# Two-layer network: chunked delta-rule recurrence with gated MLP, then sink attention

A Trainium2 kernel in Tile, and a series of changes to it. Each change is traced through the code, then its result is given.

Layer 0 handles eight units `un`, two halves for each of four head pairs, and every unit passes through `front`, `solve`, `prep`, `scan` and `post`; layer 1 is an attention layer. The stages are Python generators that `drive` resumes by priority and by a modelled clock, and the order in which they are resumed is the order in which their instructions are traced. Counters such as `solved`, `wdone`, `prepped` and `scanned` hold a generator back until another has traced what it needs, and Tile adds the semaphores between the traced accesses. `solve` builds a triangular inverse in the one shared tile `Z`, `prep` multiplies by it on TensorE to form each chunk's hop matrix, and `scan` carries the state through the chunks of 64 steps. The tiles `AR`, `SV`, `BR` and `PA` of even units come from pool `u0` and those of odd units from `u1`; `wo0_thread` closes `u0` and `rsol` and opens `woB` in their place.

## The inputs

The reference program's inputs, by name, type and shape:

~~~text
x: float32 [1, 1024, 1024]
c: float32 [1, 1024]
ada_w: float32 [2, 1024, 3072]
ada_b: float32 [2, 3072]
norm_g: float32 [2, 1024]
e_w_in: float32 [1, 1024, 3712]
e_mu: float32 [1, 1664]
e_w0: float32 [1, 512]
e_w_up: float32 [1, 64, 512]
e_a0: float32 [1, 512]
e_a_up: float32 [1, 64, 512]
e_k_k: float32 [1, 512]
e_k_a: float32 [1, 512]
e_r_k: float32 [1, 8, 64]
e_lnx_g: float32 [1, 512]
e_lnx_b: float32 [1, 512]
e_sg_ln_g: float32 [1, 512]
e_sg_ln_b: float32 [1, 512]
e_sg_w: float32 [1, 8, 128, 128]
e_sg_b: float32 [1, 8, 128]
e_w_out: float32 [1, 1024, 1024]
o_w_in: float32 [1, 1024, 2304]
o_sinks: float32 [1, 16]
o_w_out: float32 [1, 1024, 1024]
final_g: float32 [1024]
~~~

## The kernel

This version passes the check below. Parts that the changes do not touch are left out, as marked.

~~~python
import math
from contextlib import ExitStack
import numpy as np
import concourse.bacc as _bacc
import concourse.bass as bass
import concourse.tile as tile
from concourse import mybir
from concourse._compat import with_exitstack
F32 = mybir.dt.float32
F32R = mybir.dt.float32r
BF16 = mybir.dt.bfloat16
AF = mybir.ActivationFunctionType
ALU = mybir.AluOpType
AX = mybir.AxisListType
PSUM = bass.MemoryType.PSUM
DRAM = bass.MemoryType.DRAM
P = 128
D = 1024
T = 1024
KC = 8
HT = 512
NB = 8
KAPPA = 0.5 * math.exp(-0.5)
NORM_EPS = 1e-6
LNX_EPS = 64e-5
GMLP_EPS = 1e-5
BIG = 1e30
ZF = 0
COLS = {}
# ... lines 30 to 36 left out
NPAR = _n
CONSTS = {}
# ... lines 39 to 45 left out
NCON = _n
# ... lines 47 to 49 left out
LAT = {"debt": 0.7, "share": 0.4, "p1": 2.31, "uw": 3.0, "mq": 4.0, "f0": 0.5, "sv0": 4.0, "wo": 2.31, "x1": 6.0, "yf": 7.85, "fetch": 3.85, "unit_norm": 12.0, "c81": 4.0, "qt1": 1.5, "bkt": 1.0, "qt2": 20.0, "qt3": 1.65, "qt4": 1.77, "qt5": 1.2, "qt6": 1.0, "yn": 12.0, "gm_tail1": 1.0, "gm_tail2": 12.0, "lnb": 1.0, "do_ada1": 5.25, "pick1": 0.5, "hop": 1.3, "ada": 8.0}
def _consts():
    c = np.zeros((P, NCON), np.float32)
    def put(name, a):
        c[:, CONSTS[name]:CONSTS[name] + a.shape[1]] = a
# ... lines 55 to 79 left out
def tile_kernel(ctx, tc, x, cons, par, rows, ada, ada0, ew, wup, sgw, sgb, ewo, ow, owo, out, dbg=None):
# ... lines 81 to 85 left out
    def behind(op, other):
        tc.add_manual_dep(op.ins, other.name, mybir.DependencyInfo(mybir.DependencyClass.NoSync, mybir.DependencyReason.DATA), reason="paced")
    def paced(*ops):
        for op in ops:
            behind(op, last[0])
    def cost(lhsT, rhs):
        n = math.prod(rhs.shape[1:])
        m = math.prod(lhsT.shape[1:])
        if rhs.dtype == F32R:
            return max(n if n >= 256 else 4 * n, m) / 2400.0
        return max(4 * n, 2 * m, 60) / 2400.0
    def mm(out, lhsT, rhs, **kw):
        clock[0] += cost(lhsT, rhs)
        last[0] = nc.tensor.matmul(out, lhsT=lhsT, rhs=rhs, **kw).ins
    def transpose(out, in_, ident):
        clock[0] += 512 / 2400.0
        return nc.tensor.transpose(out, in_, ident)
    V = nc.vector
    S = nc.scalar
    G = nc.gpsimd
    cp = ctx.enter_context(tc.tile_pool(name="cp", bufs=1))
    wp = ctx.enter_context(tc.tile_pool(name="wp", bufs=2))
    dp = ctx.enter_context(tc.tile_pool(name="dp", bufs=1, space=DRAM))
    pp = ctx.enter_context(tc.tile_pool(name="pp", bufs=2, space=PSUM))
    pes = ExitStack()
    ps = pes.enter_context(tc.tile_pool(name="ps", bufs=2, space=PSUM, reuse_waits="tile"))
    def pproj(name):
        return pp.tile([P, HT], F32, name=name, tag="proj", bufs=2)
    def pm(name):
        return ps.tile([P, HT], F32, name=name, tag="m", bufs=2)
    def pg(name):
        return ps.tile([P, HT], F32, name=name, tag="g", bufs=1)
    def psc(name):
        return ps.tile([P, HT], F32, name=name, tag="sc", bufs=1)
    def pM():
        return ps.tile([P, HT], F32, name="pM", tag="M", bufs=1)
    con = cp.tile([P, NC0], F32, name="con")
    nc.scalar.dma_start(out=con, in_=cons[:, 0:NC0])
    prm = cp.tile([P, NPAR], F32, name="prm")
    nc.scalar.dma_start(out=prm, in_=par)
    def PC(name, i):
        return prm[:, COLS[name] + i:COLS[name] + i + 1]
# ... lines 128 to 131 left out
    nhalf = cp.tile([P, 16], F32, name="nhalf")
    G.memset(nhalf, -0.5)
    ones = cp.tile([P, 1], F32, name="ones")
    G.memset(ones, 1.0)
    der = cp.tile([P, 64], F32, name="der")
# ... lines 137 to 152 left out
    cond = cp.tile([P, 8], F32, name="cond")
    cth = cp.tile([P, 8], F32, name="cth")
# ... lines 155 to 157 left out
    scol = cp.tile([P, 16], F32, name="scol")
    bcol = cp.tile([P, 16], F32, name="bcol")
# ... lines 160 to 170 left out
    def rms_scale(xt, pool, pf):
        st = pool.tile([P, 4], F32, name="st", tag="st", bufs=4)
# ... lines 173 to 178 left out
    def h_block(layer, xn, h, c0, pool, pf, bufs, tag):
        hi, lo = h[c0 // HT]
        sl = slice(c0 % HT, c0 % HT + P)
        for g in range(2):
            gs = slice(g * 4, g * 4 + 4)
            hf = pool.tile([P, 4, P], F32, name="hf", tag=tag, bufs=bufs)
# ... lines 185 to 193 left out
    def wfetch(src):
        raws = [wp.tile([P, 4, P], F32, name="wraw", tag="wraw", bufs=3) for g in range(2)]
        for g in range(2):
            d = nc.sync.dma_start(out=raws[g], in_=src[:, g * 4:g * 4 + 4, :])
            if clock[0] < 100.0:
                behind(d, start_dma[0])
        return raws
    def wsplit(raws, pace=True, E=G):
        hi = wp.tile([P, KC, P], F32R, name="whi", tag="whi", bufs=2)
        lo = wp.tile([P, KC, P], F32R, name="wlo", tag="wlo", bufs=2)
        for g in range(2):
            gs = slice(g * 4, g * 4 + 4)
            a = S.activation(hi[:, gs, :], raws[g], AF.Copy)
            b = E.tensor_tensor(out=lo[:, gs, :], in0=raws[g], in1=hi[:, gs, :].bitcast(F32), op=ALU.subtract)
            if pace:
                paced(a, b)
        return hi, lo
    def wload(src):
        return wsplit(wfetch(src), False)
    def proj(w, h, half):
# ... lines 214 to 220 left out
        return pt
    def gproj(w, half, hs=None):
        whi, wlo = w
        hhi, hlo = (hs or h)[half]
        pt = pproj("pproj")
        for k in range(KC):
            mm(pt, lhsT=whi[:, k, :], rhs=hhi[:, k, :], start=(k == 0), stop=False)
            yield 0.0
            mm(pt, lhsT=whi[:, k, :], rhs=hlo[:, k, :], start=False, stop=False)
            yield 0.0
            mm(pt, lhsT=wlo[:, k, :], rhs=hhi[:, k, :], start=False, stop=(k == KC - 1))
            yield 0.0
        return pt
    hp = ctx.enter_context(tc.tile_pool(name="hp", bufs=1, reuse_waits="tile"))
    def new_hh(half):
        return tuple(hp.tile([P, KC, HT], F32R, name=n, tag=n + str(half)) for n in ("hi", "lo"))
    def new_h():
        return [new_hh(half) for half in range(2)]
    h = new_h()
    rfs = ExitStack()
    rt = rfs.enter_context(tc.tile_pool(name="rt", bufs=1, side="right", reuse_waits="tile"))
    BOOST = 1000000
    carry = cp.tile([P, 13], F32, name="carry")
    smask = rt.tile([P, HT], BF16, name="smask")
    G.memset(smask, 1.0)
    G.memset(smask[:, 0:HT:64], 0.0)
    wupt = rt.tile([P, 512], F32, name="wupt", tag="wupt", bufs=1)
    nc.scalar.dma_start(out=wupt, in_=wup)
    lora = rt.tile([P, T], F32, name="lora", tag="lora", bufs=1)
    oblr = rt.tile([P, P], F32R, name="oblr")
    S.activation(oblr, oblk, AF.Copy)
    def shifted(n, half, pt, dst):
        S.activation(dst, pt, AF.Copy, scale=ommu[:, n:n + 1])
        V.scalar_tensor_tensor(out=dst[:, 1:HT], in0=pt[:, 0:HT - 1], scalar=PC("mu", n), in1=dst[:, 1:HT], op0=ALU.mult, op1=ALU.add)
        if half == 0:
            S.activation(carry[:, n:n + 1], pt[:, HT - 1:HT], AF.Copy, scale=PC("mu", n))
        else:
            V.tensor_tensor(out=dst[:, 0:1], in0=dst[:, 0:1], in1=carry[:, n:n + 1], op=ALU.add)
    ks = {}
    def lora_evac(half, pt):
        sl = slice(half * HT, (half + 1) * HT)
        shifted(12, half, pt, lora[:, sl])
        S.activation(lora[0:64, sl], lora[0:64, sl], AF.Tanh)
    def krv_evac(n, j):
        def f(half, pt):
            t = rt.tile([P, HT], F32, name="krv", tag="krv", bufs=6)
            shifted(n, half, pt, t)
            ks.setdefault(2 * j + half, []).append(t)
        return f
    FIRST = ((12, lora_evac), (4, krv_evac(4, 0)), (0, krv_evac(0, 0)), (8, krv_evac(8, 0)))
    les = ExitStack()
    u1 = les.enter_context(tc.tile_pool(name="u1", bufs=1, reuse_waits="tile"))
    lp = les.enter_context(tc.tile_pool(name="lp", bufs=1, reuse_waits="tile"))
    ws = [[wp.tile([P, KC, P], F32R, name="w" + n, tag="w" + n, bufs=2) for n in ("hi", "lo")] for i in range(2)]
    ws += [[u1.tile([P, KC, P], F32R, name="w", tag=t, bufs=1) for t in ts] for ts in (("SV", "AR"), ("PA", "BR"))]
    with tc.tile_pool(name="st0", bufs=1, side="right", reuse_waits="tile") as sp, tc.manual_schedule(engines={nc.tensor.engine}):
        def xnorm(b):
            xt = sp.tile([P, D], F32, name="x0", tag="x", bufs=4)
# ... lines 279 to 286 left out
        xT = sp.tile([P, KC, HT], F32, name="xT")
# ... lines 288 to 295 left out
        def wpiece(i, g):
            gs = slice(g * 4, g * 4 + 4)
            raw = rt.tile([P, 4, P], F32, name="wr", tag="krv", bufs=6)
            tc.keep_in_program_order(nc.sync.dma_start(out=raw, in_=ew[FIRST[i][0]][:, gs, :]))
            S.activation(ws[i][0][:, gs, :], raw, AF.Copy)
            G.tensor_tensor(out=ws[i][1][:, gs, :], in0=raw, in1=ws[i][0][:, gs, :].bitcast(F32), op=ALU.subtract)
        def ada_first(q):
            acc = sp.tile([P, 4, P], F32, name="acc", tag="acc", bufs=2)
            for g in range(4):
                raw = sp.tile([P, 2, 4, P], F32, name="adaraw", tag="adaraw", bufs=4)
# ... lines 306 to 318 left out
            def col(name):
                return prm[:, COLS[name] + 2 * q:COLS[name] + 2 * q + 2]
# ... lines 321 to 323 left out
        def hsplit(k, half, hf, E):
            hi, lo = h[half]
            S.activation(hi[:, k, :], hf, AF.Copy)
            E.tensor_tensor(out=lo[:, k, :], in0=hf, in1=hi[:, k, :].bitcast(F32), op=ALU.subtract)
        def hbuild(k, E):
            hf = sp.tile([P, HT], F32, name="hf", tag="hf", bufs=2)
            V.tensor_scalar(out=hf, in0=xT[:, k, :], scalar1=scol[:, k:k + 1], scalar2=bcol[:, k:k + 1], op0=ALU.mult, op1=ALU.add)
            hsplit(k, 0, hf, E)
        def hlate(k, A, E):
# ... lines 333 to 335 left out
            hf = lp.tile([P, HT], F32, name="hf", tag="tp", bufs=2)
# ... lines 337 to 341 left out
        pts = [pproj("p0"), pproj("p1"), pM(), ps.tile([P, HT], F32, name="py", tag="y", bufs=1)]
        def first(k):
            for i in range(4):
                whi, wlo = ws[i]
                mm(pts[i], lhsT=whi[:, k, :], rhs=h[0][0][:, k, :], start=(k == 0), stop=False)
                mm(pts[i], lhsT=whi[:, k, :], rhs=h[0][1][:, k, :], start=False, stop=False)
                mm(pts[i], lhsT=wlo[:, k, :], rhs=h[0][0][:, k, :], start=False, stop=(k == KC - 1))
# ... lines 349 to 389 left out
    y0d = dp.tile([P, KC, T], F32, name="y0d")
    gated = dp.tile([2, D], F32, name="gated")
    gls = ExitStack()
    gl = gls.enter_context(tc.tile_pool(name="gl", bufs=1, reuse_waits="tile"))
    res = ExitStack()
    u0 = res.enter_context(tc.tile_pool(name="u0", bufs=1, side="right", reuse_waits="tile"))
    rsol = res.enter_context(tc.tile_pool(name="rsol", bufs=1, side="right", reuse_waits="tile"))
    rcon = rsol.tile([P, NC1 - NC0], F32, name="rcon")
    nc.scalar.dma_start(out=rcon, in_=cons[:, NC0:NC1])
    def RC(name, w):
        return rcon[:, CONSTS[name] - NC0:CONSTS[name] - NC0 + w]
    Z = rsol.tile([P, 8, P], F32, name="Z")
    G.memset(Z, 0.0)
    Sst = lp.tile([P, 64], F32, name="Sst")
    i2 = lp.tile([P, 64], F32, name="i2")
    G.tensor_tensor(out=i2, in0=ident[:, 0:64], in1=ident[:, 64:128], op=ALU.add)
    rows2 = (slice(0, 64), slice(64, 128))
    def utile(u, shape, name):
        return (u1 if u % 2 else u0).tile(shape, F32, name=name, tag=name, bufs=1)
    def tmp(nm, tag="t", bufs=5):
        return (lp if tag == "tp" else rt).tile([P, HT], F32, name=nm, tag=tag, bufs=bufs)
    def norm_scale(pt, sq, scale, eps, op0, op1, nm, pool):
        S.activation(sq, pt, AF.Square)
        st = pool.tile([P, 8], F32, name="ns" + nm, tag="ns" + nm, bufs=2)
        V.tensor_reduce(out=st, in_=sq.rearrange("p (a b) -> p a b", b=64), axis=AX.X, op=ALU.add)
        V.tensor_scalar(out=st, in0=st, scalar1=scale, scalar2=eps, op0=op0, op1=op1)
        iv = pool.tile([P, 8], F32, name="ni" + nm, tag="ni" + nm, bufs=2)
        G.tensor_tensor(out=iv, in0=st, in1=nhalf[:, 0:8], op=ALU.pow)
        V.tensor_tensor(out=sq.rearrange("p (a b) -> p a b", b=64), in0=pt.rearrange("p (a b) -> p a b", b=64), in1=iv.unsqueeze(2).to_broadcast([P, 8, 64]), op=ALU.mult)
    def front(un):
        j, half = un // 2, un % 2
        kS, rS, vS = ks.pop(un)
        ls = slice(half * HT, (half + 1) * HT)
        cj = slice(j * P, (j + 1) * P)
        def c8(a):
            return a.rearrange("p (c t) -> p c t", t=64)
        kkn = tmp("kkn")
        S.activation(kkn, kS, AF.Copy, scale=PC("kk", j))
        pw = pm("lw")
        mm(pw, lhsT=wupt[0:64, cj], rhs=lora[0:64, ls], start=True, stop=True)
        th = tmp("th")
        S.activation(th, pw, AF.Tanh, bias=w0h[:, j:j + 1], scale=0.5)
        pa = pm("la")
        mm(pa, lhsT=wupt[64:128, cj], rhs=lora[64:128, ls], start=True, stop=True)
        tha = tmp("tha")
        S.activation(tha, pa, AF.Tanh, bias=a0h[:, j:j + 1], scale=0.5)
        S.activation(th, th, AF.Identity, bias=1.0)
        L = tmp("L")
# ... lines 438 to 444 left out
        S.activation(E2, L, AF.Exp, scale=KAPPA)
        pt = pm("kt")
        for b in range(4):
            transpose(pt[:, b * P:(b + 1) * P], kkn[:, b * P:(b + 1) * P], ident)
# ... lines 449 to 458 left out
        BK = rsol.tile([P, 8, P], F32, name="BK", tag="BK", bufs=1)
# ... lines 460 to 468 left out
        qh = [rt.tile([P, HT], F32R, name="qh", tag="t", bufs=5) for n in range(2)]
# ... lines 470 to 473 left out
        AR = utile(un, [P, 2, 8, 64], "AR")
# ... lines 475 to 478 left out
        dC = lp.tile([P, 8], F32, name="dC", tag="dC", bufs=3)
# ... lines 480 to 483 left out
        SV = utile(un, [P, 8, 2, 64], "SV")
# ... lines 485 to 493 left out
        BR = utile(un, [P, 8, 2, 2, 64], "BR")
# ... lines 495 to 500 left out
        PA = utile(un, [P, 8, 2, 64], "PA")
        pt = pm("an")
        for i in range(4):
            transpose(pt[:, i * P:(i + 1) * P], AR[:, 0, 2 * i:2 * i + 2, :], ident)
        p4 = pt.rearrange("p (i e k) -> p i e k", i=4, e=2)
        for e in range(2):
            for cp in range(2):
                S.activation(PA[rows2[e], cp:8:2, 1, :], p4[rows2[cp], :, e, :], AF.Copy)
        us[un].update(SV=SV, BR=BR, PA=PA)
        scannable[0] = un + 1
        pq = pm("bon")
        for n in range(2):
            mm(pq, lhsT=oblr, rhs=qh[n], start=n == 0, stop=n == 1)
        yield lambda: posted[0] >= un - 1
        bv = lp.tile([P, HT], F32, name="bv", tag="bv", bufs=2)
        V.tensor_tensor(out=bv, in0=pq, in1=vS, op=ALU.mult)
        us[un].update(bv=bv)
    def solve(un):
        AR, BK = us[un]["AR"], us[un].pop("BK")
        yield LAT["sv0"]
        yield lambda: scannable[0] > un
        SV, BR, PA = (us[un][k] for k in ("SV", "BR", "PA"))
        AV = rsol.tile([P, 8, 64], F32, name="AV", tag="AV", bufs=1)
        def qt(nm, shape=(16, 16)):
            return rsol.tile([P, *shape], F32, name=nm, tag="q", bufs=5)
        Dg = qt("Dg")
        Dgv = Dg.rearrange("p (b c) t -> p c b t", b=2)
        N21 = rsol.tile([P, 8, 32], F32, name="N21", tag="N21", bufs=1)
        mr4 = RC("mr", 64).unsqueeze(1).to_broadcast([P, 4, 64])
        ma4 = RC("ma", 64).unsqueeze(1).to_broadcast([P, 4, 64])
        for g in range(2):
            cg = slice(g * 4, g * 4 + 4)
            pts = [pm("A"), pM()]
            for i in range(4):
                c = g * 4 + i
                for hd in range(2):
                    hs = rows2[hd]
                    mm(pts[hd][:, i * P:(i + 1) * P], lhsT=BK[hs, c, :], rhs=AR[hs, :, c, :], start=True, stop=True)
            for hd in range(2):
                os = rows2[1 - hd]
                p4 = pts[hd].rearrange("p (c t) -> p c t", t=P)
                V.tensor_tensor(out=BR[:, cg, hd, 1, :], in0=p4[:, :, 64:128], in1=mr4, op=ALU.mult)
                V.tensor_tensor(out=AV[os, cg, :], in0=p4[os, :, 0:64], in1=ma4[os], op=ALU.mult)
                b0 = hd * 64
                for qd in range(2):
                    rows = slice(b0 + qd * 32, b0 + qd * 32 + 32)
                    ac = qd * 32
                    S.activation(Dgv[rows, cg, :, :], p4[rows, :, ac:ac + 32].rearrange("p c (b t) -> p c b t", b=2), AF.Copy)
                S.activation(N21[b0:b0 + 32, cg, :], p4[b0:b0 + 32, :, 32:64], AF.Copy)
            yield LAT["qt1"]
        solving[0] = un + 1
        LN = rsol.tile([P, 16, 32], F32, name="LN", tag="LN", bufs=1)
        V.transpose(LN, Dg.rearrange("p x t -> p t x").unsqueeze(2).to_broadcast([P, 16, 2, 16]))
        LT = rsol.tile([P, 16, 8], F32, name="LT", tag="LT", bufs=1)
        S.activation(LT.rearrange("p a b -> p (a b)"), RC("lt16", 128), AF.Copy)
        m01 = RC("m01", 2)
        Lf = qt("Lf")
        V.tensor_scalar(out=Lf, in0=LN[:, :, 0:16], scalar1=m01[:, 0:1], scalar2=None, op0=ALU.mult)
        V.scalar_tensor_tensor(out=Lf, in0=LN[:, :, 16:32], scalar=m01[:, 1:2], in1=Lf, op0=ALU.mult, op1=ALU.add)
        V.memset(Lf.rearrange("p a b -> p (a b)")[:, 0:256:17], 1.0)
        LTt = LT.rearrange("p i c -> p c i")
        for i in range(1, 16):
            nc_ = i // 2 + 1
            pr = rsol.tile([P, 8, 16], F32, name="pr", tag="pr", bufs=1)
            V.tensor_tensor(out=pr[:, 0:nc_, 0:i + 1], in0=Lf[:, i:i + 1, 0:i + 1].to_broadcast([P, nc_, i + 1]), in1=LTt[:, 0:nc_, 0:i + 1], op=ALU.mult)
            V.tensor_reduce(out=LT[:, i, 0:nc_], in_=pr[:, 0:nc_, 0:i + 1], axis=AX.X, op=ALU.add)
        Tm = qt("Tm")
        V.transpose(Tm.rearrange("p x (k r) -> p k r x", r=2), LTt.unsqueeze(2).to_broadcast([P, 8, 2, 16]))
        ZT = qt("ZT", (8, 32))
        V.tensor_tensor(out=ZT.rearrange("p c (b t) -> p b c t", b=2), in0=Tm.rearrange("p (b c) t -> p b c t", b=2),
                        in1=RC("bm", 2).unsqueeze(2).unsqueeze(3).to_broadcast([P, 2, 8, 16]), op=ALU.mult)
        Zq = qt("Zq", (8, 32))
        V.transpose(Zq, ZT)
        Df = Dg.rearrange("p x t -> p (x t)")
        yield LAT["p1"]
        pt = pm("p1")
        for c in range(8):
            for e in range(2):
                mm(pt[rows2[e], c * 64:c * 64 + 64], lhsT=AV[rows2[1 - e], c, :], rhs=SV[rows2[1 - e], c, e, :], start=True, stop=True, tile_position=(64 - e * 64, e * 64))
        S.activation(PA[:, :, 0, :], pt.rearrange("p (c v) -> p c v", c=8), AF.Copy)
        yield LAT["qt2"]
        p1 = pM()
        p2 = p1[:, 256:384].rearrange("p (c t) -> p c t", t=16)
        for c in range(8):
            for qd in range(4):
                a = qd * 32
                mm(p1[a:a + 32, c * 32:c * 32 + 32], lhsT=Df[a:a + 16, 112 + c * 16:144 + c * 16], rhs=ZT[a:a + 16, c, :], start=True, stop=True, tile_position=(a, a))
        M0 = qt("M0", (8, 32))
        S.activation(M0, p1[:, 0:256].rearrange("p (c t) -> p c t", t=32), AF.Copy)
        yield LAT["qt3"]
        for c in range(8):
            for qd in range(4):
                a = qd * 32
                mm(p2[a:a + 32, c, :], lhsT=M0[a:a + 32, c, :], rhs=Zq[a:a + 32, c, 16:32], start=True, stop=True, tile_position=(a, a))
        V.tensor_tensor(out=Zq[:, :, 16:32], in0=Zq[:, :, 16:32], in1=p2, op=ALU.add)
        Tq = qt("Tq", (8, 32))
        V.transpose(Tq, Zq)
        yield lambda: wdone[0] >= un
        for qd in range(4):
            rs = slice(qd * 32, qd * 32 + 32)
            zc = qd * 32
            if qd % 2:
                V.tensor_copy(Z[rs, :, zc:zc + 32], Zq[rs])
            else:
                S.activation(Z[rs, :, zc:zc + 32], Zq[rs], AF.Copy)
        yield LAT["qt4"]
        p1 = pM()
        p1v = p1.rearrange("p (c t) -> p c t", t=64)
        for c in range(8):
            for hd in range(2):
                a, b = hd * 64, hd * 64 + 32
                mm(p1v[b:b + 32, c, 0:32], lhsT=N21[a:a + 32, c, :], rhs=Tq[a:a + 32, c, :], start=True, stop=True, tile_position=(a, b))
        M1 = qt("M1", (8, 32))
        S.activation(M1[32:64], p1v[32:64, :, 0:32], AF.Copy)
        S.activation(M1[96:128], p1v[96:128, :, 0:32], AF.Copy)
        yield LAT["qt5"]
        for c in range(8):
            for hd in range(2):
                a, b = hd * 64, hd * 64 + 32
                mm(p1v[a:a + 32, c, 32:64], lhsT=M1[b:b + 32, c, :], rhs=Zq[b:b + 32, c, :], start=True, stop=True, tile_position=(b, a))
        S.activation(Z[0:32, :, 32:64], p1v[0:32, :, 32:64], AF.Copy)
        S.activation(Z[64:96, :, 96:128], p1v[64:96, :, 32:64], AF.Copy)
        yield LAT["qt6"]
    def prep(un):
        u = us[un]
        AR, SV, BR, PA, dC = (u[k] for k in ("AR", "SV", "BR", "PA", "dC"))
        for g in range(2):
            cg = slice(g * 4, g * 4 + 4)
            pt = pm("uw")
            for i in range(4):
                mm(pt[:, i * P:(i + 1) * P], lhsT=Z[:, g * 4 + i, :], rhs=PA[:, g * 4 + i, :, :], start=True, stop=True)
            p4 = pt.rearrange("p (c a v) -> p c a v", c=4, a=2)
            S.activation(PA[:, cg, 1, :], p4[:, :, 1, :], AF.Copy)
            S.activation(SV[0:64, cg, 0, :], p4[0:64, :, 0, :], AF.Copy)
            S.activation(SV[64:128, cg, 1, :], p4[64:128, :, 0, :], AF.Copy)
        wdone[0] = un + 1
        yield LAT["uw"]
        for g in range(2):
            cg = slice(g * 4, g * 4 + 4)
            pt = pm("mq")
            for i in range(4):
                for e, hs in enumerate(rows2):
                    mm(pt[hs, i * P:(i + 1) * P], lhsT=PA[hs, g * 4 + i, 1, :], rhs=BR[hs, g * 4 + i, e, :, :], start=True, stop=True)
            p4 = pt.rearrange("p (c a v) -> p c a v", c=4, a=2)
            V.tensor_tensor(out=AR[:, 0, cg, :], in0=p4[:, :, 0, :], in1=i2.unsqueeze(1).to_broadcast([P, 4, 64]), op=ALU.add)
            V.tensor_tensor(out=AR[:, 1, cg, :], in0=p4[:, :, 1, :], in1=AR[:, 1, cg, :], op=ALU.add)
        pn = pm("pn")
        for c in range(8):
            for e, hs in enumerate(rows2):
                mm(pn[hs, c * 64:c * 64 + 64], lhsT=BR[:, c, e, 0, :], rhs=SV[:, c, e, :], start=True, stop=True)
        V.tensor_tensor(out=PA[:, :, 0, :], in0=pn.rearrange("p (c v) -> p c v", c=8), in1=dC.unsqueeze(2).to_broadcast([P, 8, 64]), op=ALU.mult)
        yield LAT["mq"]
    def scan(un):
        half, u = un % 2, us[un]
        AR, SV, BR, PA, dC = (u[k] for k in ("AR", "SV", "BR", "PA", "dC"))
        if half:
            V.tensor_copy(PA[:, 0, 1, :], Sst)
        else:
            V.tensor_copy(PA[:, 1, 1, :], PA[:, 0, 0, :])
        yield LAT["hop"]
        pc = psc("chain")
        for c in range(1 - half, 8 - half):
            yc = slice(c * 64, c * 64 + 64)
            for hs in rows2:
                mm(pc[hs, yc], lhsT=AR[hs, 0, c, :], rhs=PA[hs, c, 1, :], start=True, stop=True)
            V.scalar_tensor_tensor(out=PA[:, c + 1, 1, :] if c < 7 else Sst, in0=pc[:, yc], scalar=dC[:, c:c + 1], in1=PA[:, c, 0, :], op0=ALU.mult, op1=ALU.add)
            if c == 4:
                py = ps.tile([P, HT], F32, name="py", tag="y", bufs=1)
                for i in range(8):
                    for e, hs in enumerate(rows2):
                        mm(py[hs, i * 64:i * 64 + 64], lhsT=BR[:, i, e, 1, :], rhs=SV[:, i, e, :], start=i == 0, stop=False)
            if c < 7:
                yield LAT["hop"]
        for c in range(1 - half, 8):
            for hs in rows2:
                mm(py[hs, c * 64:c * 64 + 64], lhsT=AR[hs, 1, c, :], rhs=PA[hs, c, 1, :], start=False, stop=c == 7)
        return py
    def post(un, py):
        j, bv = un // 2, us[un]["bv"]
        sq = tmp("sqy", "tp", 2)
        norm_scale(py, sq, 1.0 / 64, LNX_EPS, ALU.mult, ALU.add, "y", lp)
        yield LAT["yn"]
        pb = pm("yt")
        for b in range(4):
            transpose(pb[:, b * P:(b + 1) * P], sq[:, b * P:(b + 1) * P], ident)
        yc = tmp("yc", "tp", 2)
        y4 = yc.rearrange("p (b c t) -> p b c t", b=4, c=2)
        p4 = pb.rearrange("p (b e t) -> p b e t", b=4, e=2)
        for e in range(2):
# ... lines 690 to 692 left out
    def silu2(pt, th):
        S.activation(th, pt, AF.Tanh, scale=0.5)
        V.scalar_tensor_tensor(out=th, in0=th, scalar=1.0, in1=pt, op0=ALU.add, op1=ALU.mult)
    tri = gl.tile([P, P], F32, name="tri")
    nc.scalar.dma_start(out=tri, in_=cons[:, NC1:NC2])
    def ghalf(nm, tag, bufs):
        return gl.tile([P, HT], F32, name=nm, tag=tag, bufs=bufs)
    def gm_consts(j):
        sgwt = gl.tile([P, 2, P], F32, name="sgwt", tag="sgwt", bufs=1)
        nc.scalar.dma_start(out=sgwt, in_=sgw[:, 2 * j:2 * j + 2, :])
        lnb = gl.tile([P, P], F32, name="lnb", tag="lnb", bufs=1)
        nc.scalar.dma_start(out=lnb, in_=rows[3, j * P:(j + 1) * P].partition_broadcast(P))
        bst = gl.tile([P, P], F32, name="bst", tag="bst", bufs=1)
# ... lines 706 to 708 left out
    def gm_tail(j, half, vT):
# ... lines 710 to 713 left out
        vn = gl.tile([P, 4, 2, 64], F32, name="vn", tag="vn", bufs=1)
# ... lines 715 to 719 left out
        st = gl.tile([P, 8], F32, name="gst", tag="gst", bufs=2)
        V.tensor_reduce(out=st, in_=sq.rearrange("p (a d) -> p a d", d=64), axis=AX.X, op=ALU.add)
        V.tensor_scalar(out=st, in0=st, scalar1=1.0 / 64, scalar2=GMLP_EPS, op0=ALU.mult, op1=ALU.add)
        rs = gl.tile([P, 8], F32, name="grs", tag="grs", bufs=2)
# ... lines 724 to 743 left out
    def do_ada(layer, part):
        for n in range(2):
            acc = ghalf("adacc", "gt", 3)
            c0 = part * D + n * HT
            for k in range(KC):
                raw = gl.tile([P, HT], F32, name="araw", tag="araw", bufs=1)
# ... lines 750 to 759 left out
            else:
# ... lines 761 to 763 left out
                nc.sync.dma_start(out=gated[layer:layer + 1, n * HT:(n + 1) * HT], in_=acc[0:1, :])
    us, gzs, uts, gated_u, gmc = {}, {}, {}, {}, {}
    solving, solved, fronts, posted, tails, scanned = [0], [0], [0], [0], [0], [0]
    solvable, pre, scannable, wdone, prepped = [0], [0], [0], [0], [0]
    def z_evac(j):
        def f(half, pt):
            gz = lp.tile([P, HT], F32, name="gz", tag="gz", bufs=2)
            silu2(pt, gz)
            gzs[2 * j + half] = gz
        return f
    def u_evac(j):
        def f(half, pt):
            uts[j, half] = ghalf("uT", "uT", 2)
            S.activation(uts[j, half], pt, AF.Copy, scale=0.5)
        return f
    def zg_evac(j):
        def f(half, pt):
            gz = ghalf("ggz", "gt", 3)
            silu2(pt, gz)
            ut = uts.pop((j, half))
            G.tensor_tensor(out=ut, in0=gz, in1=ut, op=ALU.mult)
            gated_u[j, half] = ut
        return f
    tailq = []
    def v_evac(j):
        def f(half, pt):
            vT = ghalf("vT", "gt", 3)
            S.activation(vT, pt, AF.Copy)
            tailq.append(gm_tail(j, half, vT))
        return f
    jobs = []
    for j in range(4):
        def zok(j=j):
            return posted[0] >= 2 * j and fronts[0] >= min(j + 1, ZF)
        jobs.append((21 + j, z_evac(j), zok))
    for j in range(4):
        def ok(j=j):
            return fronts[0] >= 2 * j - 1
# ... lines 802 to 804 left out
        def gok(j=j):
            return tails[0] >= 2 * j and fronts[0] >= min(j + 1, 3)
        for n, e in ((17 + j, v_evac(j)), (13 + j, u_evac(j)), (25 + j, zg_evac(j))):
            jobs.append((n, e, gok))
    def stream():
        def pick():
            for i, job in enumerate(jobs):
                if job[2]():
                    jobs.pop(i)
                    if 17 <= job[0] < 21:
                        gmc[job[0] - 17] = gm_consts(job[0] - 17)
                    return job[1], wfetch(ew[job[0]]), job[0]
            return None
        for i in range(4):
            if i == 1:
                cur = pick()
            pt = yield from gproj(ws[i], 1)
            FIRST[i][1](1, pt)
            if i == 1:
                w = wsplit(cur[1])
        while cur:
            nxt = pick()
            pt = yield from gproj(w, 0)
            cur[0](0, pt)
            if nxt:
                wn = wsplit(nxt[1])
            pt = yield from gproj(w, 1)
            if cur[2] < 12:
                yield lambda: (solvable, pre, fronts)[cur[2] // 4][0] >= 2 * (cur[2] % 4)
            cur[0](1, pt)
            while jobs and nxt is None:
                nxt = pick()
                if nxt is None:
                    yield LAT["pick1"]
                else:
                    yield LAT["fetch"]
                    wn = wsplit(nxt[1])
            cur = nxt
            if cur:
                w = wn
        done["h1"] = new_h()
    def prioritised(gen, offset):
        val = None
        while True:
            with tc.high_priority(offset=offset):
                try:
                    val = next(gen)
                except StopIteration:
                    return
            yield val
    def fronts_thread():
        for un in range(8):
            yield lambda: len(ks.get(un, ())) == 3 and solving[0] >= un
            yield from prioritised(front(un), BOOST)
            fronts[0] = un + 1
    def solve_thread():
        for un in range(8):
            yield lambda: solvable[0] > un
            yield from prioritised(solve(un), BOOST)
            solved[0] = un + 1
    def scan_gen(un):
        py = yield from scan(un)
        scanned[0] = un + 1
        threads.append([1, post_gen(un, py), clock[0], None])
    def post_gen(un, py):
        yield from prioritised(post(un, py), BOOST)
        yield lambda: un in gzs
        j, half = un // 2, un % 2
        gz = gzs.pop(un)
        V.scalar_tensor_tensor(out=gz, in0=us.pop(un)["bv"], scalar=lbh[:, j:j + 1], in1=gz, op0=ALU.add, op1=ALU.mult)
        nc.sync.dma_start(out=y0d[:, j, half * HT:(half + 1) * HT], in_=gz)
        posted[0] = un + 1
    def prep_thread():
        for un in range(8):
            yield lambda: solved[0] > un
            yield from prioritised(prep(un), BOOST)
            prepped[0] = un + 1
    def scan_thread():
        for un in range(8):
            yield lambda: prepped[0] > un
            yield from prioritised(scan_gen(un), 2 * BOOST)
    def tail_thread():
        while tails[0] < 8:
            yield lambda: bool(tailq)
            yield from tailq.pop(0)
            tails[0] += 1
    def ada_thread():
        yield lambda: fronts[0] >= 1
        for layer, part in ((1, 0), (1, 1), (0, 2), (1, 2)):
            yield from do_ada(layer, part)
        done["ada"] = True
    x1d = dp.tile([T, D], F32, name="x1d")
    done = {}
    stored = [0]
    def wo0_thread():
        wo = done["wo0"] = []
        pool = None
        def alloc(i):
            if i < 6:
                return [rt.tile([P, HT], F32R, name="wo", tag="krv" if i < 3 else "t", bufs=6 if i < 3 else 5) for n in range(2)] if i < 5 else \
                    [rt.tile([P, HT], F32R, name="wo", tag=t, bufs=b) for t, b in (("t", 5), ("wupt", 1))]
            if i == 6:
                t = rt.tile([P, 2, HT], F32R, name="wo", tag="lora")
                return [t[:, 0, :], t[:, 1, :]]
            return [pool.tile([P, HT], F32R, name="wo", tag="wo", bufs=18) for n in range(2)]
        yield lambda: fronts[0] == 8
        for i in range(16):
            if i == 7:
                yield lambda: wdone[0] == 8 and scanned[0] >= 7
                res.close()
                pool = wes.enter_context(tc.tile_pool(name="woB", bufs=1, side="right", reuse_waits="tile"))
            raw = wp.tile([P, HT], F32, name="woraw", tag="wraw", bufs=3)
            nc.sync.dma_start(out=raw, in_=ewo[i // 2 * P:(i // 2 + 1) * P, i % 2 * HT:(i % 2 + 1) * HT])
            yield LAT["wo"]
            hi, lo = alloc(i)
            wo.append((hi, lo))
            a = S.activation(hi, raw, AF.Copy)
            b = (V if i % 2 else G).tensor_tensor(out=lo, in0=raw, in1=hi.bitcast(F32), op=ALU.subtract)
            paced(a, b)
        done["wo"] = True
    def x1_tail(b, x1):
# ... lines 926 to 930 left out
        yield LAT["x1"]
        h_block(1, x1, done["h1"], b * P, gl, pm, 3, "gt")
        stored[0] += 1
    def out0_thread():
        yield lambda: "h1" in done and "wo" in done and "ada" in done and posted[0] >= 7 and tails[0] >= 7
        gate = []
        for n in range(2):
            ns = slice(n * HT, (n + 1) * HT)
            g, b = gl.tile([P, HT], F32, name="gate", tag="uT", bufs=2), gl.tile([P, HT], F32, name="gateb", tag="gt", bufs=3)
            nc.scalar.dma_start(out=g, in_=gated[0, ns].partition_broadcast(P))
            nc.scalar.dma_start(out=b, in_=rows[0, ns].partition_broadcast(P))
            V.tensor_tensor(out=g, in0=g, in1=b, op=ALU.add)
            gate.append(g)
        wo = done["wo0"]
        def fetch(b):
            raws = [wp.tile([P, 4, P], F32, name="wraw", tag="wraw", bufs=3) for g in range(2)]
            for g in range(2):
                nc.sync.dma_start(out=raws[g], in_=y0d[:, g * 4:g * 4 + 4, b * P:(b + 1) * P])
            return raws
        nxt = fetch(0)
        yield LAT["yf"]
        for b in range(NB):
            if nxt is None:
                yield lambda: posted[0] == 8 and tails[0] == 8
                nxt = fetch(b)
                yield LAT["yf"]
            yh, yl = wsplit(nxt, True, V)
            nxt = None
            if b + 1 < NB and (b + 1 < 4 or posted[0] == 8 and tails[0] == 8):
                nxt = fetch(b + 1)
            yield lambda: stored[0] >= b - 1
            xt = [lp.tile([P, HT], F32, name="xr", tag=t, bufs=2) for t in ("bv", "gz")]
            for n in range(2):
                nc.scalar.dma_start(out=xt[n], in_=x[b * P:(b + 1) * P, n * HT:(n + 1) * HT])
            for n in range(2):
                ns = slice(n * HT, (n + 1) * HT)
                pt = pproj("op")
                for k in range(KC):
                    for m, (u, w) in enumerate(((yh, 0), (yh, 1), (yl, 0))):
                        mm(pt, lhsT=u[:, k, :], rhs=wo[2 * k + n][w], start=(k == 0 and m == 0), stop=(k == KC - 1 and m == 2))
                        yield 0.0
                V.tensor_tensor(out=pt, in0=pt, in1=gate[n], op=ALU.mult)
                V.tensor_tensor(out=xt[n], in0=pt, in1=xt[n], op=ALU.add)
            threads.append([3, x1_tail(b, xt), clock[0], None])
            if b == NB - 2:
                raws = wfetch(ow[8])
        done["w8"] = wsplit(raws)
        raws = wfetch(ow[9])
        yield lambda: stored[0] >= 4
        done["k0"] = yield from gproj(done["w8"], 0, done["h1"])
        done["w9"] = wsplit(raws)
        done["v0"] = yield from gproj(done["w9"], 0, done["h1"])
    wes = ExitStack()
    threads = [[0, scan_thread(), 0.0, None], [1, prep_thread(), 0.0, None], [1, solve_thread(), 0.0, None], [2, fronts_thread(), 0.0, None],
               [4, tail_thread(), 0.0, None], [5, ada_thread(), 0.0, None], [6, stream(), 0.0, None], [5, wo0_thread(), 0.0, None], [7, out0_thread(), 0.0, None]]
    def drive():
        clock[0] = debt = 0.0
        while threads:
            threads.sort(key=lambda t: t[0])
            live = []
            for t in threads:
                if t[3] is not None and t[3]():
                    t[3], t[2] = None, clock[0]
                if t[3] is None:
                    live.append(t)
            assert live, "no thread can go on"
            ready = [t for t in live if t[2] <= clock[0] + 1e-9]
            go = next((t for t in ready if t[0] >= 6), None) if debt > LAT["debt"] else None
            go = go or (ready[0] if ready else None)
            if go is None:
                go = min(live, key=lambda t: t[2])
                debt = max(0.0, debt - (go[2] - clock[0]))
                clock[0] = go[2]
            t0 = clock[0]
            try:
                v = next(go[1])
            except StopIteration:
                threads.remove(go)
                continue
            debt = max(0.0, debt + (clock[0] - t0) * (LAT["share"] if go[0] < 6 else -1.0))
            if callable(v):
                go[3] = v
            else:
                go[2] = clock[0] + v
# ... lines 1015 to 1024 left out
    ps = ctx.enter_context(tc.tile_pool(name="ps1", bufs=2, space=PSUM, reuse_waits="tile"))
    def p1(tag):
        return ps.tile([P, HT], F32, name="p" + tag, tag=tag, bufs=2)
    ypl = ctx.enter_context(tc.tile_pool(name="ypl", bufs=1, side="right", reuse_waits="tile"))
    y = ypl.tile([P, KC, T], F32, name="y1")
    at = ctx.enter_context(tc.tile_pool(name="at", bufs=1, side="right", reuse_waits="tile"))
    nsink = at.tile([P, 16], F32, name="nsink")
    nc.scalar.dma_start(out=nsink, in_=rows[4, 0:16].partition_broadcast(P))
    V.tensor_scalar(out=nsink, in0=nsink, scalar1=-1.0, scalar2=None, op0=ALU.mult)
    alibi = at.tile([P, 2 * P], F32, name="alibi")
    nc.scalar.dma_start(out=alibi, in_=cons[:, NC2:NCON])
    KH = [at.tile([P, T], F32R, name=f"KH{g}") for g in range(2)]
    KL = [at.tile([P, T], F32R, name=f"KL{g}") for g in range(2)]
# ... lines 1038 to 1047 left out
    VV = at.tile([P, NB, 2, 2, 64], F32R, name="VV")
    for half in range(2):
        vt = at.tile([P, HT], F32, name="vt", tag="zth", bufs=2)
# ... lines 1051 to 1060 left out
    def attend(n, half, Q, bias):
        g = n // 4
        for i2 in range(2):
            po = ps.tile([P, 2, 2, P], F32, name="po", tag="O", bufs=2)
            for i1 in range(2):
# ... lines 1066 to 1071 left out
                Sx = at.tile([P, 2, 2 * P + 2], F32, name="Sx", tag="Sx", bufs=5)
                nm = at.tile([P, 2], F32, name="nm", tag="nm", bufs=4)
                sm = at.tile([P, 2], F32, name="sm", tag="sm", bufs=4)
# ... lines 1075 to 1085 left out
                rc = at.tile([P, 2], F32, name="rc", tag="rc", bufs=4)
# ... lines 1087 to 1095 left out
                PH = at.tile([P, 2, 2 * P], F32R, name="PH", tag="PH", bufs=2)
                PL = at.tile([P, 2, 2 * P], F32R, name="PL", tag="PL", bufs=2)
# ... lines 1098 to 1108 left out
            cm = at.tile([P, 2, P], F32, name="cm", tag="cm", bufs=2)
# ... lines 1110 to 1115 left out
    def zgate(n, w, half):
        sl = slice(half * HT, (half + 1) * HT)
        pt = proj(w, h, half)
        th = at.tile([P, HT], F32, name="zth", tag="zth", bufs=2)
        S.activation(th, pt, AF.Tanh, scale=0.5)
        V.scalar_tensor_tensor(out=y[:, n, sl], in0=th, scalar=1.0, in1=pt, op0=ALU.add, op1=ALU.mult)
    def qproj(n, w, half):
        pt = proj(w, h, half)
        Q = []
        for e in range(2):
# ... lines 1126 to 1128 left out
            q = at.tile([P, HT], F32R, name="Q", tag=tag, bufs=bufs)
# ... lines 1130 to 1143 left out
    def biases(n):
        bias = []
        for e in range(2):
            slope = 2.0 ** (-8.0 * (2 * n + e + 1) / 16)
            bt = at.tile([P, 2 * P], F32, name="bias", tag="bias", bufs=4)
# ... lines 1149 to 1161 left out
    for n in range(2):
        hi, lo = new_hh(n)
        for k in range(KC):
            raw = wp.tile([P, HT], F32, name="wraw", tag="wraw", bufs=3)
# ... lines 1166 to 1175 left out
    def half_tiles(name, tag, bufs, src, dt=F32):
        ts = [at.tile([P, HT], dt, name=name, tag=tag, bufs=bufs) for n in range(2)]
        for n in range(2):
            nc.scalar.dma_start(out=ts[n], in_=src(slice(n * HT, (n + 1) * HT)))
        return ts
# ... lines 1181 to 1185 left out
    for b in range(NB):
        sl = slice(b * P, (b + 1) * P)
        yh = wp.tile([P, KC, P], F32R, name="yh", tag="whi", bufs=2)
        yl = wp.tile([P, KC, P], F32R, name="yl", tag="wlo", bufs=2)
# ... lines 1190 to 1192 left out
        st = at.tile([P, 4], F32, name="st", tag="st", bufs=4)
# ... lines 1194 to 1219 left out
def _col(a):
    return a.reshape(-1, P).T
# ... lines 1222 to 1234 left out
    def tiles(w):
        n = w.shape[1] // P
        return np.ascontiguousarray(w.reshape(KC, P, n, P).transpose(2, 1, 0, 3))
# ... lines 1238 to 1252 left out
def kernel(**inputs):
# ... lines 1254 to 1256 left out
    args = {
        k: nc.dram_tensor(k, a.shape, mybir.dt.from_np(a.dtype), kind="ExternalInput").ap()
        for k, a in arrays.items()
    }
    args["out"] = nc.dram_tensor("out", (T, D), F32, kind="ExternalOutput").ap()
# ... lines 1262 to 1266 left out
~~~

## The check

Each version is built for the chip and then run in the instruction-level simulator with its race detector on. The run must end, and the outputs must be finite and agree with the reference within bounds. A version can fail by a data race (a PSUM bank conflict among them), a semaphore race, a deadlock, NaN or inf, wrong values, a read of memory that it has not written, or a refusal by the build. The simulator fills memory that was never written with NaN and refuses most reads of bytes that still belong to an earlier tile. Tile gives a tile its slot at its first write; tiles of one tag take their slots in the order in which the code first writes them, while other ready work may be reordered; a deadlock over slots is found when the kernel is built.

## Change 1, to the kernel above

~~~diff
--- before.py
+++ after.py
@@ -595,7 +595,9 @@
         V.tensor_tensor(out=Zq[:, :, 16:32], in0=Zq[:, :, 16:32], in1=p2, op=ALU.add)
         Tq = qt("Tq", (8, 32))
         V.transpose(Tq, Zq)
-        yield lambda: wdone[0] >= un
+        yield lambda: hopped[0] >= un
+        for e in range(2):
+            G.memset(Z[e * 64 + 32:e * 64 + 64, :, e * 64:e * 64 + 32], 0.0)
         for qd in range(4):
             rs = slice(qd * 32, qd * 32 + 32)
             zc = qd * 32
@@ -642,7 +644,8 @@
                 for e, hs in enumerate(rows2):
                     mm(pt[hs, i * P:(i + 1) * P], lhsT=PA[hs, g * 4 + i, 1, :], rhs=BR[hs, g * 4 + i, e, :, :], start=True, stop=True)
             p4 = pt.rearrange("p (c a v) -> p c a v", c=4, a=2)
-            V.tensor_tensor(out=AR[:, 0, cg, :], in0=p4[:, :, 0, :], in1=i2.unsqueeze(1).to_broadcast([P, 4, 64]), op=ALU.add)
+            for e, hs in enumerate(rows2):
+                V.tensor_tensor(out=Z[hs, cg, hs], in0=p4[hs, :, 0, :], in1=i2[hs].unsqueeze(1).to_broadcast([64, 4, 64]), op=ALU.add)
             V.tensor_tensor(out=AR[:, 1, cg, :], in0=p4[:, :, 1, :], in1=AR[:, 1, cg, :], op=ALU.add)
         pn = pm("pn")
         for c in range(8):
@@ -661,8 +664,9 @@
         pc = psc("chain")
         for c in range(1 - half, 8 - half):
             yc = slice(c * 64, c * 64 + 64)
-            for hs in rows2:
-                mm(pc[hs, yc], lhsT=AR[hs, 0, c, :], rhs=PA[hs, c, 1, :], start=True, stop=True)
+            mm(pc[:, yc], lhsT=Z[:, c, :], rhs=PA[:, c, 1, :], start=True, stop=True)
+            if c == 7 - half:
+                hopped[0] = un + 1
             V.scalar_tensor_tensor(out=PA[:, c + 1, 1, :] if c < 7 else Sst, in0=pc[:, yc], scalar=dC[:, c:c + 1], in1=PA[:, c, 0, :], op0=ALU.mult, op1=ALU.add)
             if c == 4:
                 py = ps.tile([P, HT], F32, name="py", tag="y", bufs=1)
@@ -764,7 +768,7 @@
                 nc.sync.dma_start(out=gated[layer:layer + 1, n * HT:(n + 1) * HT], in_=acc[0:1, :])
     us, gzs, uts, gated_u, gmc = {}, {}, {}, {}, {}
     solving, solved, fronts, posted, tails, scanned = [0], [0], [0], [0], [0], [0]
-    solvable, pre, scannable, wdone, prepped = [0], [0], [0], [0], [0]
+    solvable, pre, scannable, wdone, hopped, prepped = [0], [0], [0], [0], [0], [0]
     def z_evac(j):
         def f(half, pt):
             gz = lp.tile([P, HT], F32, name="gz", tag="gz", bufs=2)
@@ -910,7 +914,7 @@
         yield lambda: fronts[0] == 8
         for i in range(16):
             if i == 7:
-                yield lambda: wdone[0] == 8 and scanned[0] >= 7
+                yield lambda: hopped[0] == 8
                 res.close()
                 pool = wes.enter_context(tc.tile_pool(name="woB", bufs=1, side="right", reuse_waits="tile"))
             raw = wp.tile([P, HT], F32, name="woraw", tag="wraw", bufs=3)
~~~

The hop matrices move from `AR[:, 0]` into the diagonal blocks of `Z`, `scan` takes one matmul per hop over both heads, and `hopped` gates the reuse of `Z` and `res.close()`. Two things are to be checked: whether every block of `Z` read by the `uw` and `pc` matmuls holds its intended value or zero, and whether `hopped` rises only once the unit's last read of `Z` is traced.

`G.memset(Z, 0.0)` clears the whole tile once, and the writers in `solve` and `prep` touch only its two 64-by-64 diagonal squares. `prep` now fills both squares with hop matrices. The next `solve` writes four diagonal 32-blocks, then `Z[0:32, :, 32:64]` and `Z[64:96, :, 96:128]`, and its memset clears `Z[32:64, :, 0:32]` and `Z[96:128, :, 64:96]`. These eight blocks make up both squares, so `uw` reads the inverse and zeros. Both `uw` groups are traced before `mq` overwrites `Z`. `pc` contracts over 128 rows, and the zero off-diagonal squares keep the heads apart.

The hops run over `range(1 - half, 8 - half)`, whose last index is `7 - half`; `hopped[0] = un + 1` follows that matmul. `solve` of `un` waits for `hopped[0] >= un`, so unit `un - 1` has no read of `Z` left. After the earlier scans, that scan waits only for `prepped[0] > un - 1`, and for nothing from `solve(un)`, so no wait is circular.

`scan_thread` is serial. At `hopped[0] == 8` units 0 to 6 are fully scanned, and unit 7's remaining scan operands lie in `u1`, `lp` and PSUM, which stay open.

Verdict: it passes the check.

Result: the version passed the check.

## Change 2, on top of change 1

This one passes the check and is taken as given; a later change starts from it.

~~~diff
--- before.py
+++ after.py
@@ -521,11 +521,11 @@
         yield lambda: scannable[0] > un
         SV, BR, PA = (us[un][k] for k in ("SV", "BR", "PA"))
         AV = rsol.tile([P, 8, 64], F32, name="AV", tag="AV", bufs=1)
-        def qt(nm, shape=(16, 16)):
-            return rsol.tile([P, *shape], F32, name=nm, tag="q", bufs=5)
-        Dg = qt("Dg")
+        def qt(nm, tag, shape=(16, 16), bufs=1):
+            return rsol.tile([P, *shape], F32, name=nm, tag=tag, bufs=bufs)
+        Dg = qt("Dg", "Dg")
         Dgv = Dg.rearrange("p (b c) t -> p c b t", b=2)
-        N21 = rsol.tile([P, 8, 32], F32, name="N21", tag="N21", bufs=1)
+        N21 = rsol.tile([P, 8, 32], F32, name="N21", tag="N21", bufs=2)
         mr4 = RC("mr", 64).unsqueeze(1).to_broadcast([P, 4, 64])
         ma4 = RC("ma", 64).unsqueeze(1).to_broadcast([P, 4, 64])
         for g in range(2):
@@ -549,14 +549,15 @@
                 S.activation(N21[b0:b0 + 32, cg, :], p4[b0:b0 + 32, :, 32:64], AF.Copy)
             yield LAT["qt1"]
         solving[0] = un + 1
-        LN = rsol.tile([P, 16, 32], F32, name="LN", tag="LN", bufs=1)
-        V.transpose(LN, Dg.rearrange("p x t -> p t x").unsqueeze(2).to_broadcast([P, 16, 2, 16]))
         LT = rsol.tile([P, 16, 8], F32, name="LT", tag="LT", bufs=1)
         S.activation(LT.rearrange("p a b -> p (a b)"), RC("lt16", 128), AF.Copy)
         m01 = RC("m01", 2)
-        Lf = qt("Lf")
-        V.tensor_scalar(out=Lf, in0=LN[:, :, 0:16], scalar1=m01[:, 0:1], scalar2=None, op0=ALU.mult)
-        V.scalar_tensor_tensor(out=Lf, in0=LN[:, :, 16:32], scalar=m01[:, 1:2], in1=Lf, op0=ALU.mult, op1=ALU.add)
+        Lf = qt("Lf", "Lf")
+        for x in (slice(0, 8), slice(8, 16)):
+            LN = qt("LN", "LN", (8, 32))
+            V.transpose(LN, Dg[:, :, x].rearrange("p x t -> p t x").unsqueeze(2).to_broadcast([P, 8, 2, 16]))
+            V.tensor_scalar(out=Lf[:, x, :], in0=LN[:, :, 0:16], scalar1=m01[:, 0:1], scalar2=None, op0=ALU.mult)
+            V.scalar_tensor_tensor(out=Lf[:, x, :], in0=LN[:, :, 16:32], scalar=m01[:, 1:2], in1=Lf[:, x, :], op0=ALU.mult, op1=ALU.add)
         V.memset(Lf.rearrange("p a b -> p (a b)")[:, 0:256:17], 1.0)
         LTt = LT.rearrange("p i c -> p c i")
         for i in range(1, 16):
@@ -564,12 +565,12 @@
             pr = rsol.tile([P, 8, 16], F32, name="pr", tag="pr", bufs=1)
             V.tensor_tensor(out=pr[:, 0:nc_, 0:i + 1], in0=Lf[:, i:i + 1, 0:i + 1].to_broadcast([P, nc_, i + 1]), in1=LTt[:, 0:nc_, 0:i + 1], op=ALU.mult)
             V.tensor_reduce(out=LT[:, i, 0:nc_], in_=pr[:, 0:nc_, 0:i + 1], axis=AX.X, op=ALU.add)
-        Tm = qt("Tm")
+        Tm = qt("Tm", "LN")
         V.transpose(Tm.rearrange("p x (k r) -> p k r x", r=2), LTt.unsqueeze(2).to_broadcast([P, 8, 2, 16]))
-        ZT = qt("ZT", (8, 32))
+        ZT = qt("ZT", "Z3", (8, 32), 3)
         V.tensor_tensor(out=ZT.rearrange("p c (b t) -> p b c t", b=2), in0=Tm.rearrange("p (b c) t -> p b c t", b=2),
                         in1=RC("bm", 2).unsqueeze(2).unsqueeze(3).to_broadcast([P, 2, 8, 16]), op=ALU.mult)
-        Zq = qt("Zq", (8, 32))
+        Zq = qt("Zq", "Z3", (8, 32), 3)
         V.transpose(Zq, ZT)
         Df = Dg.rearrange("p x t -> p (x t)")
         yield LAT["p1"]
@@ -580,20 +581,25 @@
         S.activation(PA[:, :, 0, :], pt.rearrange("p (c v) -> p c v", c=8), AF.Copy)
         yield LAT["qt2"]
         p1 = pM()
-        p2 = p1[:, 256:384].rearrange("p (c t) -> p c t", t=16)
         for c in range(8):
             for qd in range(4):
                 a = qd * 32
                 mm(p1[a:a + 32, c * 32:c * 32 + 32], lhsT=Df[a:a + 16, 112 + c * 16:144 + c * 16], rhs=ZT[a:a + 16, c, :], start=True, stop=True, tile_position=(a, a))
-        M0 = qt("M0", (8, 32))
+        M0 = qt("M0", "Z3", (8, 32), 3)
         S.activation(M0, p1[:, 0:256].rearrange("p (c t) -> p c t", t=32), AF.Copy)
+        us[un].update(N21=N21, Zq=Zq, M0=M0)
+    def invert(un):
+        N21, Zq, M0 = (us[un].pop(k) for k in ("N21", "Zq", "M0"))
+        def qt(nm, tag, shape=(16, 16), bufs=1):
+            return rsol.tile([P, *shape], F32, name=nm, tag=tag, bufs=bufs)
         yield LAT["qt3"]
+        p2 = pM()[:, 0:128].rearrange("p (c t) -> p c t", t=16)
         for c in range(8):
             for qd in range(4):
                 a = qd * 32
                 mm(p2[a:a + 32, c, :], lhsT=M0[a:a + 32, c, :], rhs=Zq[a:a + 32, c, 16:32], start=True, stop=True, tile_position=(a, a))
         V.tensor_tensor(out=Zq[:, :, 16:32], in0=Zq[:, :, 16:32], in1=p2, op=ALU.add)
-        Tq = qt("Tq", (8, 32))
+        Tq = qt("Tq", "Z3", (8, 32), 3)
         V.transpose(Tq, Zq)
         yield lambda: hopped[0] >= un
         for e in range(2):
@@ -612,10 +618,11 @@
             for hd in range(2):
                 a, b = hd * 64, hd * 64 + 32
                 mm(p1v[b:b + 32, c, 0:32], lhsT=N21[a:a + 32, c, :], rhs=Tq[a:a + 32, c, :], start=True, stop=True, tile_position=(a, b))
-        M1 = qt("M1", (8, 32))
+        M1 = N21
         S.activation(M1[32:64], p1v[32:64, :, 0:32], AF.Copy)
         S.activation(M1[96:128], p1v[96:128, :, 0:32], AF.Copy)
         yield LAT["qt5"]
+        p1v = pM().rearrange("p (c t) -> p c t", t=64)
         for c in range(8):
             for hd in range(2):
                 a, b = hd * 64, hd * 64 + 32
@@ -768,7 +775,7 @@
                 nc.sync.dma_start(out=gated[layer:layer + 1, n * HT:(n + 1) * HT], in_=acc[0:1, :])
     us, gzs, uts, gated_u, gmc = {}, {}, {}, {}, {}
     solving, solved, fronts, posted, tails, scanned = [0], [0], [0], [0], [0], [0]
-    solvable, pre, scannable, wdone, hopped, prepped = [0], [0], [0], [0], [0], [0]
+    halved, solvable, pre, scannable, wdone, hopped, prepped = [0], [0], [0], [0], [0], [0], [0]
     def z_evac(j):
         def f(half, pt):
             gz = lp.tile([P, HT], F32, name="gz", tag="gz", bufs=2)
@@ -865,6 +872,11 @@
         for un in range(8):
             yield lambda: solvable[0] > un
             yield from prioritised(solve(un), BOOST)
+            halved[0] = un + 1
+    def invert_thread():
+        for un in range(8):
+            yield lambda: halved[0] > un
+            yield from prioritised(invert(un), BOOST)
             solved[0] = un + 1
     def scan_gen(un):
         py = yield from scan(un)
@@ -985,7 +997,7 @@
         done["w9"] = wsplit(raws)
         done["v0"] = yield from gproj(done["w9"], 0, done["h1"])
     wes = ExitStack()
-    threads = [[0, scan_thread(), 0.0, None], [1, prep_thread(), 0.0, None], [1, solve_thread(), 0.0, None], [2, fronts_thread(), 0.0, None],
+    threads = [[0, scan_thread(), 0.0, None], [1, prep_thread(), 0.0, None], [1, invert_thread(), 0.0, None], [1, solve_thread(), 0.0, None], [2, fronts_thread(), 0.0, None],
                [4, tail_thread(), 0.0, None], [5, ada_thread(), 0.0, None], [6, stream(), 0.0, None], [5, wo0_thread(), 0.0, None], [7, out0_thread(), 0.0, None]]
     def drive():
         clock[0] = debt = 0.0
~~~

## Change 3, on top of change 2

~~~diff
--- before.py
+++ after.py
@@ -601,9 +601,7 @@
         V.tensor_tensor(out=Zq[:, :, 16:32], in0=Zq[:, :, 16:32], in1=p2, op=ALU.add)
         Tq = qt("Tq", "Z3", (8, 32), 3)
         V.transpose(Tq, Zq)
-        yield lambda: hopped[0] >= un
-        for e in range(2):
-            G.memset(Z[e * 64 + 32:e * 64 + 64, :, e * 64:e * 64 + 32], 0.0)
+        yield lambda: wdone[0] >= un
         for qd in range(4):
             rs = slice(qd * 32, qd * 32 + 32)
             zc = qd * 32
@@ -651,8 +649,7 @@
                 for e, hs in enumerate(rows2):
                     mm(pt[hs, i * P:(i + 1) * P], lhsT=PA[hs, g * 4 + i, 1, :], rhs=BR[hs, g * 4 + i, e, :, :], start=True, stop=True)
             p4 = pt.rearrange("p (c a v) -> p c a v", c=4, a=2)
-            for e, hs in enumerate(rows2):
-                V.tensor_tensor(out=Z[hs, cg, hs], in0=p4[hs, :, 0, :], in1=i2[hs].unsqueeze(1).to_broadcast([64, 4, 64]), op=ALU.add)
+            V.tensor_tensor(out=AR[:, 0, cg, :], in0=p4[:, :, 0, :], in1=i2.unsqueeze(1).to_broadcast([P, 4, 64]), op=ALU.add)
             V.tensor_tensor(out=AR[:, 1, cg, :], in0=p4[:, :, 1, :], in1=AR[:, 1, cg, :], op=ALU.add)
         pn = pm("pn")
         for c in range(8):
@@ -671,9 +668,8 @@
         pc = psc("chain")
         for c in range(1 - half, 8 - half):
             yc = slice(c * 64, c * 64 + 64)
-            mm(pc[:, yc], lhsT=Z[:, c, :], rhs=PA[:, c, 1, :], start=True, stop=True)
-            if c == 7 - half:
-                hopped[0] = un + 1
+            for hs in rows2:
+                mm(pc[hs, yc], lhsT=AR[hs, 0, c, :], rhs=PA[hs, c, 1, :], start=True, stop=True)
             V.scalar_tensor_tensor(out=PA[:, c + 1, 1, :] if c < 7 else Sst, in0=pc[:, yc], scalar=dC[:, c:c + 1], in1=PA[:, c, 0, :], op0=ALU.mult, op1=ALU.add)
             if c == 4:
                 py = ps.tile([P, HT], F32, name="py", tag="y", bufs=1)
@@ -775,7 +771,7 @@
                 nc.sync.dma_start(out=gated[layer:layer + 1, n * HT:(n + 1) * HT], in_=acc[0:1, :])
     us, gzs, uts, gated_u, gmc = {}, {}, {}, {}, {}
     solving, solved, fronts, posted, tails, scanned = [0], [0], [0], [0], [0], [0]
-    halved, solvable, pre, scannable, wdone, hopped, prepped = [0], [0], [0], [0], [0], [0], [0]
+    halved, solvable, pre, scannable, wdone, prepped = [0], [0], [0], [0], [0], [0]
     def z_evac(j):
         def f(half, pt):
             gz = lp.tile([P, HT], F32, name="gz", tag="gz", bufs=2)
@@ -926,7 +922,7 @@
         yield lambda: fronts[0] == 8
         for i in range(16):
             if i == 7:
-                yield lambda: hopped[0] == 8
+                yield lambda: wdone[0] == 8 and scanned[0] >= 7
                 res.close()
                 pool = wes.enter_context(tc.tile_pool(name="woB", bufs=1, side="right", reuse_waits="tile"))
             raw = wp.tile([P, HT], F32, name="woraw", tag="wraw", bufs=3)
~~~

The hop matrices return from `Z` to `AR[:, 0]` with two matmuls per hop, the memset of `Z` goes, and `wdone` and `scanned` replace `hopped`. Two things are to be checked: whether `wdone[0] >= un` places every read of `Z` for the earlier unit before `invert` rewrites it, and whether all uses of `u0` and `rsol` tiles are traced before `res.close()`.

`prep` sets `wdone[0] = un + 1` after both `uw` groups. The hop sum now goes to `AR[:, 0, cg, :]` and `scan` multiplies by `AR[hs, 0, c, :]`, so the `uw` matmuls are the readers of `Z`; at `wdone[0] >= un` those of unit `un - 1` are all traced, ahead of `invert`'s rewrite. `invert` writes four diagonal 32-blocks and the two blocks `Z[0:32, :, 32:64]` and `Z[64:96, :, 96:128]`, and the hop sum no longer reaches `Z`, so the other blocks keep the zeros of `G.memset(Z, 0.0)`. The old `AR[:, 0]` is read by the `an` transposes and by the `A` matmuls, both traced before `solved[0] > un` lets `prep` start.

`res` holds `u0` and `rsol`. The last even unit is 6, and `scanned[0] >= 7` follows its final `py` matmuls. `wdone[0] == 8` needs `solved[0] > 7`, so `solve` and `invert` have finished with `rcon`, `AV`, `N21` and the small tiles, and `uw` of unit 7 has read `Z`. What unit 7 still traces uses no tile of `u0` or `rsol`, so `woB` tiles wait only on work already traced.

Verdict: it passes the check.

Result: the version passed the check.

## Change 4, on top of change 1

~~~diff
--- before.py
+++ after.py
@@ -644,8 +644,7 @@
                 for e, hs in enumerate(rows2):
                     mm(pt[hs, i * P:(i + 1) * P], lhsT=PA[hs, g * 4 + i, 1, :], rhs=BR[hs, g * 4 + i, e, :, :], start=True, stop=True)
             p4 = pt.rearrange("p (c a v) -> p c a v", c=4, a=2)
-            for e, hs in enumerate(rows2):
-                V.tensor_tensor(out=Z[hs, cg, hs], in0=p4[hs, :, 0, :], in1=i2[hs].unsqueeze(1).to_broadcast([64, 4, 64]), op=ALU.add)
+            V.tensor_tensor(out=AR[:, 0, cg, :], in0=p4[:, :, 0, :], in1=i2.unsqueeze(1).to_broadcast([P, 4, 64]), op=ALU.add)
             V.tensor_tensor(out=AR[:, 1, cg, :], in0=p4[:, :, 1, :], in1=AR[:, 1, cg, :], op=ALU.add)
         pn = pm("pn")
         for c in range(8):
~~~

In `prep`, the sum of the `mq` product and `i2` is written to `AR[:, 0]` instead of to the diagonal blocks of `Z`. Two things are to be checked: whether the old contents of `AR[:, 0]` have no reader left when the sum is written, and whether the `lhsT` that `scan` uses for the `pc` matmul holds that sum.

The old contents of `AR[:, 0]` are read by `front`, in the transposes of `AR[:, 0, 2 * i:2 * i + 2, :]`, and by `solve`, in the matmuls with `rhs=AR[hs, :, c, :]`. Both are traced before `solved[0]` passes `un`, and `prep_thread` waits for `solved[0] > un`. The overwrite therefore destroys nothing that is still needed.

`scan` issues `mm(pc[:, yc], lhsT=Z[:, c, :], rhs=PA[:, c, 1, :], start=True, stop=True)`, and takes only `AR[hs, 1, c, :]` from `AR`. `prep` no longer writes `Z`, and `solve` of the next unit stays behind `hopped[0] >= un`. During the hops `Z` therefore still holds this unit's triangular inverse, the operand of `uw`. The sum of the `mq` product and `i2` sits in `AR[:, 0]`, which `scan` does not use.

Each hop thus multiplies the state by the inverse in place of the transition matrix. In half 0 the first hop is `c = 1`, so the state is wrong from chunk 2 onward, and `Sst` carries it into half 1. Everything read is initialised and ordered; the wrong states enter `py` through `rhs=PA[hs, c, 1, :]`, and the output values are wrong.

Verdict: it gives wrong values.

Result: the version gave wrong values.

~~~text
output 0 (1, 1024, 1024): relative error 2.817e-02 (under 2e-2 is asked for); farthest at (0, 388, 213): -14.327608108520508 for -60.518455505371094
~~~
